# A change to a kernel

A Trainium2 kernel in Tile. Each change is traced through the code before it is run; then its result is given, and at the end why.

## The inputs

From the reference program:

~~~python
D_MODEL = 1024
BATCH = 1
SEQ = 512
DEPTH = 2
N_A = DEPTH // 2
N_B = DEPTH - N_A
GLA_HEADS = 4
GLA_QK = D_MODEL // 2
GLA_V = D_MODEL
GLA_HEAD_K = GLA_QK // GLA_HEADS
GLA_HEAD_V = GLA_V // GLA_HEADS
GATE_RANK = 16
GATE_TAU = 16.0
GLA_CHUNK = 64
GLA_IN = 2 * GLA_QK + 2 * GLA_V + GATE_RANK
SB_HEADS = 16
SB_HEAD_DIM = D_MODEL // SB_HEADS
BLOCK_Q = 128
D_FF = 4 * D_MODEL
DEEPNORM_ALPHA = (2.0 * DEPTH) ** 0.25
DEEPNORM_BETA = (8.0 * DEPTH) ** -0.25
LN_EPS = 1e-5
RMS_EPS = 1e-6
kernel_name = "yoco_gla_stickbreaking_deepnorm"
_drawn_inputs = setup_inputs
def setup_inputs(seed: int = 0) -> dict:
    key = jax.random.key(seed)
    ks = jax.random.split(key, 16)
    nrm = lambda k, shape, s: jax.random.normal(k, shape, jnp.float32) * s
    return {
        "x": nrm(ks[0], (BATCH, SEQ, D_MODEL), 1.0),
        "gla_w_in": nrm(ks[1], (N_A, D_MODEL, GLA_IN), D_MODEL ** -0.5),
        "gla_w_a2": nrm(ks[2], (N_A, GATE_RANK, GLA_QK), GATE_RANK ** -0.5),
        "gla_b_a": nrm(ks[3], (N_A, GLA_QK), 0.1),
        "gla_norm_g": 1.0 + nrm(ks[4], (N_A, GLA_HEAD_V), 0.02),
        "gla_w_o": nrm(ks[5], (N_A, GLA_V, D_MODEL), GLA_V ** -0.5 * DEEPNORM_BETA),
        "kv_w": nrm(ks[6], (D_MODEL, 2 * D_MODEL), D_MODEL ** -0.5),
        "sb_w_q": nrm(ks[7], (N_B, D_MODEL, D_MODEL), D_MODEL ** -0.5),
        "sb_w_o": nrm(ks[8], (N_B, D_MODEL, D_MODEL), D_MODEL ** -0.5 * DEEPNORM_BETA),
        "mlp_w_up": nrm(ks[9], (DEPTH, D_MODEL, D_FF), D_MODEL ** -0.5),
        "mlp_w_down": nrm(ks[10], (DEPTH, D_FF, D_MODEL), D_FF ** -0.5 * DEEPNORM_BETA),
        "ln_g": 1.0 + nrm(ks[11], (DEPTH, 2, D_MODEL), 0.02),
        "ln_b": nrm(ks[12], (DEPTH, 2, D_MODEL), 0.02),
    }
def setup_inputs(seed=0):
    import zlib
    import numpy as np
    out = dict(_drawn_inputs(seed))
    spreads = {}
    factors = {'gla_b_a': 6.289, 'gla_norm_g': 8.0}
    for name, (base, spread) in spreads.items():
        noise = np.random.default_rng([zlib.crc32(name.encode()), seed]).standard_normal(out[name].shape)
        drawn = base * np.exp(spread * noise) if base else spread * noise
        out[name] = __import__('jax').numpy.asarray(drawn.astype(out[name].dtype))
    for name, factor in factors.items():
        out[name] = (out[name] * factor).astype(out[name].dtype)
    return out
~~~

## The kernel

This version passes the check below.

~~~python
import math
from contextlib import ExitStack
import concourse.bass as bass
import concourse.tile as tile
from concourse import mybir
from concourse._compat import with_exitstack
F32 = mybir.dt.float32
F32R = mybir.dt.float32r
I32 = mybir.dt.int32
AF = mybir.ActivationFunctionType
ALU = mybir.AluOpType
P = 128
S = 512
D = 1024
NT = S // P
NK = D // P
DFF = 4096
QK = 512
HV = 256
GH = 4
RANK = 16
CH = 64
SBH = 16
DH = 64
ALPHA = 4.0 ** 0.25
LN_EPS = 1e-5
RMS_EPS = 1e-6
ZCAP = 40.0
@with_exitstack
def yoco_kernel(ctx: ExitStack, tc: tile.TileContext, x, gla_w_in, gla_w_a2, gla_b_a, gla_norm_g,
                gla_w_o, kv_w, sb_w_q, sb_w_o, mlp_w_up, mlp_w_down, ln_g, ln_b, out):
    nc = tc.nc
    x2 = x[0]
    out2 = out[0]
    w_in = gla_w_in[0]
    const = ctx.enter_context(tc.tile_pool(name="const", bufs=1))
    big = ctx.enter_context(tc.tile_pool(name="big", bufs=1))
    wts = ctx.enter_context(tc.tile_pool(name="wts", bufs=1))
    psp = ctx.enter_context(tc.tile_pool(name="psp", bufs=8, space=bass.MemoryType.PSUM))
    uid = [0]
    def nm(s):
        uid[0] += 1
        return f"{s}{uid[0]}"
    def bank():
        return psp.tile([P, 512], F32, tag="b", name=nm("ps"))
    def row_tile():
        return big.tile([P, D], F32, tag="h", bufs=4, name=nm("h"))
    def unit(dtype):
        return big.tile([P, 4, 512], dtype, tag="T", bufs=8, name=nm("T"))
    def split_piece(src, a):
        raw = wts.tile([P, 1024], F32, tag="raw", bufs=3, name=nm("raw"))
        nc.sync.dma_start(out=raw.rearrange("p (a b) -> p a b", a=a), in_=src)
        return split_tile(raw, a)
    def split_tile(raw, a):
        v = lambda w: w.rearrange("p (a b) -> p a b", a=a)
        hi = wts.tile([P, 1024], F32R, tag="hi", bufs=6, name=nm("hi"))
        nc.scalar.activation(hi, raw, AF.Copy)
        lo = wts.tile([P, 1024], F32R, tag="lo", bufs=6, name=nm("lo"))
        nc.vector.tensor_tensor(lo, raw, hi.bitcast(F32), op=ALU.subtract)
        return v(hi), v(lo)
    def block(w, r0, c0):
        return w[r0:r0 + 256, c0:c0 + 512].rearrange("(a p) c -> p a c", p=P)
    def pieces_512(w, r0, nkt, c0):
        got = []
        for kp in range(nkt // 2):
            hi, lo = split_piece(block(w, r0 + 256 * kp, c0), 2)
            got += [(hi[:, 0, :], lo[:, 0, :]), (hi[:, 1, :], lo[:, 1, :])]
        return got
    def piece_128(w, c0):
        hi, lo = split_piece(w[:, c0:c0 + 128].rearrange("(a p) c -> p a c", p=P), 8)
        return [(hi[:, k, :], lo[:, k, :]) for k in range(8)]
    def mm3(ps, a, b, first, last):
        nc.tensor.matmul(ps, lhsT=a[0], rhs=b[0], start=first, stop=False)
        nc.tensor.matmul(ps, lhsT=a[0], rhs=b[1], start=False, stop=False)
        nc.tensor.matmul(ps, lhsT=a[1], rhs=b[0], start=False, stop=last)
    def put(hi, lo, ps, keep=lambda ins: ins):
        keep(nc.scalar.activation(hi, ps, AF.Copy))
        keep(nc.vector.tensor_tensor(lo, ps, hi.bitcast(F32), op=ALU.subtract))
    class Split:
        def __init__(self, n=2):
            self.hi, self.lo = [], []
            for _ in range(n):
                self.grow()
        def grow(self):
            self.hi.append(unit(F32R))
            self.lo.append(unit(F32R))
        def k(self, kt, c0=0, cn=512):
            u, i = divmod(kt, 4)
            return self.hi[u][:, i, c0:c0 + cn], self.lo[u][:, i, c0:c0 + cn]
    def transpose_into(sp, u, t, src, **how):
        ps = bank()
        for i in range(4):
            nc.tensor.transpose(out=ps[:, 128 * i:128 * i + 128], in_=src[:, 128 * i:128 * i + 128], identity=ident)
        c = slice(128 * t, 128 * t + 128)
        put(sp.hi[u][:, :, c], sp.lo[u][:, :, c], ps.rearrange("p (a b) -> p a b", a=4), **how)
    nc.scalar.preload_act_table_set("natural_log_exp_and_others")
    def tri(pool, name, dtype, val, fill, pattern, op, mult, base=0):
        t = pool.tile([P, P], dtype, name=name)
        nc.gpsimd.memset(t, val)
        nc.gpsimd.affine_select(out=t, in_=t, pattern=pattern, compare_op=op, fill=fill, base=base,
                                channel_multiplier=mult)
        return t
    ident = tri(const, "ident", F32, 0.0, 1.0, [[-1, P]], ALU.not_equal, 1)
    mhalf = const.tile([P, GH * NT], F32, name="mhalf")
    nc.gpsimd.memset(mhalf, -0.5)
    def lnvec(l, i):
        g = const.tile([P, D], F32, tag="lng", name=nm("lng"))
        b = const.tile([P, D], F32, tag="lnb", name=nm("lnb"))
        nc.sync.dma_start(out=g, in_=ln_g[l, i].partition_broadcast(P))
        nc.sync.dma_start(out=b, in_=ln_b[l, i].partition_broadcast(P))
        return g, b
    def lncols(l, i):
        g = const.tile([P, NK], F32, tag="gcol", name=nm("gcol"))
        b = const.tile([P, NK], F32, tag="bcol", name=nm("bcol"))
        nc.sync.dma_start(out=g, in_=ln_g[l, i].rearrange("(k p) -> p k", p=P))
        nc.sync.dma_start(out=b, in_=ln_b[l, i].rearrange("(k p) -> p k", p=P))
        return g, b
    def small(n, tag):
        return const.tile([P, n], F32, tag=tag, bufs=2, name=nm(tag))
    class Rows:
        def __init__(self):
            self.h = row_tile()
            self.st = self.less = None
        def add(self, n, ps, first, last=False, op=ALU.add):
            h = self.h[:, 512 * n:512 * n + 512]
            if first:
                nc.vector.scalar_tensor_tensor(h, h, ALPHA, ps, op0=ALU.mult, op1=op)
            else:
                nc.vector.tensor_tensor(h, h, ps, op=op)
            if last:
                self.stat(n, h)
        def stat(self, n, h):
            if self.st is None:
                self.st = const.tile([P, 2, 6], F32, tag="bst", bufs=5, name=nm("bst"))
            nc.vector.bn_stats(out=self.st[:, n, :], in_=h)
        def stats(self):
            mv = small(2, "mv")
            nc.vector.bn_aggr(out=mv, in_=self.st)
            self.st = None
            ve = small(1, "ve")
            nc.vector.tensor_scalar(ve, mv[:, 1:2], LN_EPS, None, op0=ALU.add)
            rs = small(1, "rs")
            nc.gpsimd.tensor_tensor(rs, ve, mhalf[:, 0:1], op=ALU.pow)
            self.mean, self.rs = mv[:, 0:1], rs
        def centre(self):
            nc.vector.tensor_scalar(self.h, self.h, self.mean, self.rs, op0=ALU.subtract, op1=ALU.mult)
        def affine(self, vec):
            for v, op in zip(vec, (ALU.mult, ALU.add)):
                for n in range(2):
                    c = slice(512 * n, 512 * n + 512)
                    nc.vector.tensor_tensor(self.h[:, c], self.h[:, c], v[:, c], op=op)
        def stats_apart(self, work):
            room = work()
            junk = room[:, 0:D]
            total, less, squares, ve, rs = (room[:, D + 8 * i:D + 8 * i + 1] for i in range(5))
            nc.scalar.activation(junk, self.h, AF.Copy, accum_out=total)
            nc.vector.tensor_scalar(less, total, -1.0 / D, None, op0=ALU.mult)
            nc.scalar.activation(junk, self.h, AF.Square, bias=less, accum_out=squares)
            nc.vector.tensor_scalar(ve, squares, 1.0 / D, LN_EPS, op0=ALU.mult, op1=ALU.add)
            nc.gpsimd.tensor_tensor(rs, ve, mhalf[:, 0:1], op=ALU.pow)
            self.less, self.rs = less, rs
        def norm(self, vec, done, pieces):
            g, b = vec
            h = self.h
            if self.less is not None:
                nc.vector.scalar_tensor_tensor(h, h, self.less, g, op0=ALU.add, op1=ALU.mult)
            else:
                nc.vector.scalar_tensor_tensor(h, h, self.mean, g, op0=ALU.subtract, op1=ALU.mult)
            for c in pieces:
                nc.vector.scalar_tensor_tensor(h[:, c], h[:, c], self.rs, b[:, c], op0=ALU.mult, op1=ALU.add)
                done(c)
    def turn_affine(sp, u, t, src, cols, y):
        g, b = cols
        ps = bank()
        for i in range(4):
            nc.tensor.transpose(out=ps[:, 128 * i:128 * i + 128], in_=src[:, 128 * i:128 * i + 128], identity=ident)
        for i in range(4):
            k, c = 4 * u + i, slice(128 * i, 128 * i + 128)
            nc.scalar.activation(y[:, c], ps[:, c], AF.Identity, bias=b[:, k:k + 1], scale=g[:, k:k + 1])
        c = slice(128 * t, 128 * t + 128)
        put(sp.hi[u][:, :, c], sp.lo[u][:, :, c], y.rearrange("p (a b) -> p a b", a=4))
    def by_tiles(mm):
        for t in range(NT):
            mm(t)
            yield t
            if t > 0:
                yield ~(t - 1)
    def finish(steps, cols, hs, sp, work):
        def turn(t, work):
            for u in range(2):
                turn_affine(sp, u, t, hs[t].h[:, 512 * u:512 * u + 512], cols, work())
        rest = list(range(NT))
        for t in steps:
            if t < 0:
                turn(~t, work)
                rest.remove(~t)
            else:
                hs[t].stats()
                hs[t].centre()
        return [lambda work, t=t: turn(t, work) for t in rest]
    def rows(sp, t, pcs, ks):
        ps = bank()
        for i, k in enumerate(ks):
            mm3(ps, sp.k(k, 128 * t, 128), pcs[i], i == 0, i == len(ks) - 1)
        return ps
    def cols(sp, pcs, mid=None):
        ps = bank()
        for k in range(8):
            if mid:
                mid(k)
            mm3(ps, pcs[k], sp.k(k), k == 0, k == 7)
        return ps
    K8 = range(8)
    def seven(a1, a2, weights, pool, hs, fresh, norms=(), mid=None, ends=False):
        tt = nc.vector.tensor_tensor
        lo_t, hi_t = slice(0, 256), slice(256, 512)
        a11, a21, a12, a22 = a1[:, :, lo_t], a1[:, :, hi_t], a2[:, :, lo_t], a2[:, :, hi_t]
        bs = []
        def more(b, h, k, j):
            nc.gpsimd.dma_start(out=b.rearrange("p (a b) -> p a b", a=2), in_=weights(k, h, j), accum_op=ALU.add)
        for h in range(2):
            four_b = []
            for k, j, other in ((1, 1, (0, 1)), (0, 1, (0, 0)), (0, 0, None), (1, 0, None)):
                b = pool.tile([P, 1024], F32, tag="B", bufs=8, name=nm("B"))
                nc.sync.dma_start(out=b.rearrange("p (a b) -> p a b", a=2), in_=weights(k, h, j))
                if other:
                    more(b, h, *other)
                four_b.append(b)
            bs.append(four_b)
        def split_a(a):
            u = unit(F32R)
            put(u[:, :, lo_t], u[:, :, hi_t], a)
            return lambda k, s: (u[:, k, 128 * s:128 * s + 128], u[:, k, 256 + 128 * s:384 + 128 * s])
        def split_b(i):
            got = []
            for h in range(2):
                hi, lo = split_tile(bs[h][i], 2)
                got += [(hi[:, 0, :], lo[:, 0, :]), (hi[:, 1, :], lo[:, 1, :])]
            return got
        def plain_b(k, j):
            got = []
            for h in range(2):
                hi, lo = split_piece(weights(k, h, j), 2)
                got += [(hi[:, 0, :], lo[:, 0, :]), (hi[:, 1, :], lo[:, 1, :])]
            return got
        seen = set()
        ys, xs, zs = ([None, None] for _ in range(3))
        def add(s, banks, i, j, last=False):
            hs[2 * i + s].add(j, banks[s], fresh and (i, j, s) not in seen, last and 2 * i + s in norms,
                              ALU.subtract if j else ALU.add)
            seen.add((i, j, s))
        def part(s, a, b, banks, opens, closes):
            if opens:
                banks[s] = bank()
            for k in range(4):
                for x, y in ((0, 0), (0, 1), (1, 0)):
                    nc.tensor.matmul(banks[s], lhsT=a(k, s)[x], rhs=b[k][y],
                                     start=opens and (k, x, y) == (0, 0, 0),
                                     stop=closes and (k, x, y) == (3, 1, 0), skip_group_check=True)
        def product(a, b, banks, opens, closes, i, j, last=False):
            for s in range(2):
                part(s, a, b, banks, opens, closes)
                add(s, banks, i, j, last)
        s1, s2 = (lambda u: (u[:, :, lo_t], u[:, :, hi_t]))(unit(F32))
        product(split_a(a11), split_b(2), ys, True, False, 0, 0)
        second = split_a(a12), split_b(3)
        if mid:
            mid()
        minus = lambda out, a, b: nc.vector.scalar_tensor_tensor(out, a, -1.0, b, op0=ALU.mult, op1=ALU.subtract)
        tt(a21, a11, a21, op=ALU.subtract)
        seventh = split_a(a21)
        minus(s2, a21, a22)
        minus(s1, s2, a11)
        third = split_a(s1), split_b(1)
        for h, (b22, b12, b11, b21) in enumerate(bs):
            if ends:
                more(b11, h, 0, 1)
                more(b11, h, 1, 1)
            else:
                tt(b11, b22, b11, op=ALU.add)
        product(*second, xs, True, True, 0, 0, last=True)
        fourth = split_a(s2), split_b(2)
        product(*third, zs, True, False, 1, 1)
        minus(a12, a12, s2)
        for h, (b22, b12, b11, b21) in enumerate(bs):
            if ends:
                for k, j in ((0, 0), (0, 1), (1, 1)):
                    more(b21, h, k, j)
            else:
                tt(b21, b21, b11, op=ALU.add)
        product(*fourth, ys, False, False, 0, 1)
        p3, p7 = (split_a(a12), plain_b(1, 1)), (seventh, split_b(0))
        p4 = split_a(a22), split_b(3)
        for s in range(2):
            part(s, *p3, zs, False, True)
            add(s, zs, 0, 1, last=True)
            yield s
        for s in range(2):
            part(s, *p7, ys, False, False)
            add(s, ys, 1, 1, last=True)
            yield ~s
        for s in range(2):
            part(s, *p4, ys, False, True)
            add(s, ys, 1, 0, last=True)
            yield 2 + s
    gl = tc.tile_pool(name="gla", bufs=1, reuse_waits="tile")
    glp = gl.__enter__()
    gp = tc.tile_pool(name="gate", bufs=1, reuse_waits="tile")
    amask = tri(glp, "amask", I32, 1, 0.0, [[1, P]], ALU.is_ge, -1)
    normg = glp.tile([P, HV], F32, name="normg")
    cs = glp.tile([P, GH, S], F32, name="cs")
    ss = glp.tile([P, GH, NT], F32, name="ss")
    rstd = glp.tile([P, GH, NT], F32, name="rstd")
    gtp = gp.__enter__()
    onerow = gtp.tile([CH, 1], F32, name="onerow")
    nc.gpsimd.memset(onerow, 0.0)
    nc.gpsimd.affine_select(out=onerow, in_=onerow, pattern=[[0, 1]], compare_op=ALU.not_equal, fill=1.0,
                            base=-RANK, channel_multiplier=1)
    def gate_weights():
        wa_raw = gtp.tile([P, 8, RANK], F32, name="wa_raw")
        nc.sync.dma_start(out=wa_raw, in_=w_in[:, 2 * QK + 2 * D:].rearrange("(a p) c -> p a c", p=P))
        wa = gtp.tile([P, 8, P], F32R, name="wa")
        nc.gpsimd.memset(wa.bitcast(F32), 0.0)
        nc.scalar.activation(wa[:, :, 0:RANK], wa_raw, AF.Copy)
        nc.vector.tensor_tensor(wa[:, :, 32:32 + RANK], wa_raw, wa[:, :, 0:RANK].bitcast(F32), op=ALU.subtract)
        a2 = gtp.tile([P, QK], F32, name="a2")
        nc.gpsimd.memset(a2, 0.0)
        for o in (0, CH):
            nc.sync.dma_start(out=a2[o:o + RANK, :], in_=gla_w_a2[0])
            nc.sync.dma_start(out=a2[o + RANK:o + RANK + 1, :], in_=gla_b_a[0:1, :])
            nc.sync.dma_start(out=a2[o + 32:o + 32 + RANK, :], in_=gla_w_a2[0])
        a2_hi = gtp.tile([P, QK], F32R, name="a2_hi")
        a2_lo = gtp.tile([P, QK], F32R, name="a2_lo")
        put(a2_hi, a2_lo, a2)
        nc.sync.dma_start(out=normg, in_=gla_norm_g[0].partition_broadcast(P))
        return wa, a2_hi, a2_lo
    xs, pss = [row_tile() for _ in range(NT)], [bank() for _ in range(NT)]
    pcs = []
    xT = Split()
    vT = [(unit(F32R), unit(F32R)) for _ in range(2)]
    warm = bank()
    for i in range(9):
        nc.tensor.transpose(out=warm[:, :P], in_=ident, identity=ident)
    todo = []
    for u in range(2):
        for t in range(NT):
            nc.sync.dma_start(out=xs[t][:, 512 * u:512 * u + 512],
                              in_=x2[128 * t:128 * t + 128, 512 * u:512 * u + 512])
            if t % 2 == 0:
                trio = [wts.tile([P, 1024], dt, tag=tag, bufs=n, name=nm(tag))
                        for tag, dt, n in (("raw", F32, 3), ("hi", F32R, 6), ("lo", F32R, 6))]
            raw, hi, lo = (w[:, 512 * (t % 2):512 * (t % 2) + 512] for w in trio)
            k = 4 * u + t
            nc.sync.dma_start(out=raw, in_=w_in[128 * k:128 * k + 128, 2 * QK:2 * QK + 512])
            transpose_into(xT, u, t, xs[t][:, 512 * u:512 * u + 512], keep=tc.keep_in_program_order)
            put(hi, lo, raw, keep=tc.keep_in_program_order)
            pcs.append((hi, lo))
            if k == 5:
                wa, a2_hi, a2_lo = gate_weights()
            todo.append([(t, q) for q in range(4 * u, k)] + [(j, k) for j in range(t + 1)])
            for j, kk in todo.pop(0) if len(todo) > 1 else ():
                mm3(pss[j], xT.k(kk, 128 * j, 128), pcs[kk], kk == 0, kk == 7)
    for j, kk in todo.pop():
        mm3(pss[j], xT.k(kk, 128 * j, 128), pcs[kk], kk == 0, kk == 7)
    for t in range(NT):
        put(vT[0][0][:, t, :], vT[0][1][:, t, :], pss[t])
    gmask = gtp.tile([P, S], F32, name="gmask")
    nc.gpsimd.memset(gmask, 1.0)
    nc.gpsimd.memset(gmask.rearrange("p (c i) -> p c i", i=CH)[:, :, 0:1], 0.0)
    ps = bank()
    for k in range(8):
        xh, xl = xT.k(k)
        nc.tensor.matmul(ps, lhsT=wa[:, k, :], rhs=xh, start=(k == 0), stop=False)
        nc.tensor.matmul(ps, lhsT=wa[:, k, :], rhs=xl, start=False, stop=(k == 7))
    a1 = gtp.tile([P, S], F32R, name="a1")
    nc.scalar.activation(a1[:CH, :], ps[:CH, :], AF.Identity, bias=onerow)
    nc.vector.scalar_tensor_tensor(a1[CH:, :], ps[:CH, :], onerow, a1[:CH, :].bitcast(F32), op0=ALU.add,
                                   op1=ALU.subtract)
    pcs = pieces_512(w_in, 0, 8, 2 * QK + 512)
    for h in range(GH):
        ps = rows(xT, h, pcs, K8)
        put(vT[1][0][:, h, :], vT[1][1][:, h, :], ps)
        ps = bank()
        c = slice(128 * h, 128 * h + 128)
        nc.tensor.matmul(ps, lhsT=a2_hi[:, c], rhs=a1, start=True, stop=False)
        nc.tensor.matmul(ps, lhsT=a2_lo[:CH, c], rhs=a1[:CH, :], start=False, stop=True)
        e = gtp.tile([P, S], F32, tag="e", bufs=3, name=nm("e"))
        nc.vector.tensor_scalar(e, ps, -1.0, ZCAP, op0=ALU.mult, op1=ALU.min)
        nc.scalar.activation(e, e, AF.Exp)
        nc.scalar.activation(e, e, AF.Ln, bias=1.0)
        nc.vector.scalar_tensor_tensor(e, ps, -1.0, e, op0=ALU.mult, op1=ALU.max)
        nc.vector.tensor_tensor_scan(cs[:, h, :], gmask, e, 0.0, op0=ALU.mult, op1=ALU.add)
    os_ = [row_tile() for _ in range(NT)]
    gp.__exit__(None, None, None)
    hp = tc.tile_pool(name="heads", bufs=1, reuse_waits="tile")
    hdp = hp.__enter__()
    def g2(dtype=F32):
        return hdp.tile([P, 512], dtype, tag="g2", bufs=16, name=nm("g"))
    def halves(src, n=512):
        hi, lo = g2(F32R), g2(F32R)
        put(hi[:, :n], lo[:, :n], src[:, :n])
        return hi, lo
    c4 = lambda a: a.rearrange("p (t c i) -> p t c i", c=2, i=CH)
    class Head:
        def __init__(self, h):
            self.h = h
        def decays(self):
            h = self.h
            b = cs[:, h, :]
            b3 = b.rearrange("p (c i) -> p c i", i=CH)
            last = b3[:, :, CH - 1:CH]
            self.e1, self.e2, self.e3 = g2(), g2(), g2()
            nc.vector.tensor_tensor(self.e3.rearrange("p (c i) -> p c i", i=CH), b3,
                                    last.broadcast_to([P, 8, CH]), op=ALU.subtract)
            nc.scalar.activation(self.e2, b, AF.Exp, scale=1.0 / 16.0)
            nc.scalar.activation(self.e3, self.e3, AF.Exp, scale=1.0 / 16.0)
            nc.scalar.activation(self.e1, b, AF.Exp, scale=-1.0 / 16.0)
            dec = hdp.tile([P, NT, 2], F32, tag="dec", bufs=2, name=nm("dec"))
            nc.scalar.activation(dec.rearrange("p a (b o) -> p (a b) o", o=1), last, AF.Exp, scale=-1.0 / 16.0)
            self.dec2 = hdp.tile([P, NT, 1], F32, tag="dec2", bufs=2, name=nm("dec2"))
            nc.vector.tensor_tensor(self.dec2, dec[:, :, 0:1], dec[:, :, 1:2], op=ALU.mult)
            self.fq = hdp.tile([P, NT, 2, 1], F32, tag="fq", bufs=2, name=nm("fq"))
            self.fk = hdp.tile([P, NT, 2, 1], F32, tag="fk", bufs=2, name=nm("fk"))
            nc.gpsimd.memset(self.fq, 1.0)
            nc.gpsimd.memset(self.fk, 1.0)
            nc.gpsimd.tensor_copy(out=self.fq[:, :, 1, :], in_=dec[:, :, 0:1])
            nc.gpsimd.tensor_copy(out=self.fk[:, :, 0, :], in_=dec[:, :, 1:2])
        def keys(self):
            ps = cols(xT, piece_128(w_in, QK + 128 * self.h))
            self.kd, self.ke, self.k2 = self.e2, self.e3, g2()
            nc.vector.tensor_tensor(self.ke, ps, self.e3, op=ALU.mult)
            nc.vector.tensor_tensor(self.kd, ps, self.e2, op=ALU.mult)
            nc.vector.tensor_tensor(c4(self.k2), c4(self.ke), self.fk.broadcast_to([P, NT, 2, CH]), op=ALU.mult)
        def queries(self):
            ps = cols(xT, piece_128(w_in, 128 * self.h))
            self.qd, self.q2 = self.e1, g2()
            nc.vector.scalar_tensor_tensor(self.qd, ps, 128.0 ** -0.5, self.e1, op0=ALU.mult, op1=ALU.mult)
            nc.vector.tensor_tensor(c4(self.q2), c4(self.qd), self.fq.broadcast_to([P, NT, 2, CH]), op=ALU.mult)
            self.q2 = halves(self.q2)
        def scores(self):
            kd, qd, ke = self.kd, self.qd, self.ke
            kps = bank()
            for t in range(NT - 1):
                c = slice(128 * t, 128 * t + 128)
                nc.tensor.transpose(out=kps[:, c], in_=self.k2[:, c], identity=ident)
            self.kr = halves(kps, 384)
            aps = bank()
            for t in range(NT):
                c = slice(128 * t, 128 * t + 128)
                nc.tensor.matmul(aps[:, c], lhsT=kd[:, c], rhs=qd[:, c], start=True, stop=True)
                nc.tensor.matmul(aps[0:CH, 128 * t + CH:128 * t + 128], lhsT=ke[:, 128 * t:128 * t + CH],
                                 rhs=qd[:, 128 * t + CH:128 * t + 128], start=True, stop=True)
            att = g2()
            nc.gpsimd.memset(att, 0.0)
            nc.vector.copy_predicated(att.rearrange("p (t c) -> p t c", t=NT),
                                      amask.unsqueeze(1).broadcast_to([P, NT, P]),
                                      aps.rearrange("p (t c) -> p t c", t=NT))
            self.att = halves(att)
        def outputs(self):
            h = self.h
            vc = 256 * (h % 2)
            v = lambda t: tuple(w[:, t, vc:vc + HV] for w in vT[h // 2])
            part = lambda w, t: tuple(a[:, 128 * t:128 * t + 128] for a in w)
            sts, splits = [None], [None]
            for t in range(NT - 1):
                ups = bank()[:, :HV]
                mm3(ups, part(self.kr, t), v(t), True, True)
                st = hdp.tile([P, HV], F32, tag="state", bufs=4, name=nm("state"))
                if t == 0:
                    nc.vector.tensor_copy(out=st, in_=ups)
                else:
                    nc.vector.scalar_tensor_tensor(st, sts[t], self.dec2[:, t, :], ups, op0=ALU.mult, op1=ALU.add)
                sts.append(st)
                splits.append([hdp.tile([P, HV], F32R, tag="split", bufs=6, name=nm("split")) for _ in range(2)])
                put(*splits[-1], st)
            for t in range(NT):
                ops = bank()[:, :HV]
                mm3(ops, part(self.att, t), v(t), True, t == 0)
                if t > 0:
                    mm3(ops, part(self.q2, t), splits[t], False, True)
                junk = hdp.tile([P, HV], F32, tag="junk", bufs=2, name=nm("junk"))
                nc.scalar.activation(junk, ops, AF.Square, accum_out=ss[:, h, t:t + 1])
                nc.vector.tensor_tensor(os_[t][:, HV * h:HV * h + HV], ops, normg, op=ALU.mult)
            nc.vector.tensor_scalar(ss[:, h, :], ss[:, h, :], 1.0 / HV, RMS_EPS, op0=ALU.mult, op1=ALU.add)
            nc.gpsimd.tensor_tensor(rstd[:, h, :], ss[:, h, :], mhalf[:, :NT], op=ALU.pow)
    heads = [Head(h) for h in range(GH)]
    heads[0].decays()
    heads[0].keys()
    heads[0].queries()
    for h in range(1, GH):
        heads[h].decays()
        heads[h].keys()
        heads[h - 1].scores()
        heads[h].queries()
        heads[h - 1].outputs()
    onT = []
    def gate(t, n, pcs):
        ps = rows(xT, t, pcs, K8)
        sg = sgs()
        nc.scalar.activation(sg, ps, AF.Silu)
        for j in range(2):
            h = 2 * n + j
            c = slice(HV * h, HV * h + HV)
            nc.vector.scalar_tensor_tensor(os_[t][:, c], os_[t][:, c], rstd[:, h, t:t + 1],
                                           sg[:, HV * j:HV * j + HV], op0=ALU.mult, op1=ALU.mult)
    def turn_gated(t, n):
        ps = bank()
        for i in range(4):
            c = slice(128 * i, 128 * i + 128)
            nc.tensor.transpose(out=ps[:, c], in_=os_[t][:, 512 * n + 128 * i:512 * n + 128 * i + 128], identity=ident)
        nc.scalar.activation(onT[n][:, :, 128 * t:128 * t + 128], ps.rearrange("p (a b) -> p a b", a=4), AF.Copy)
    pcs = pieces_512(w_in, 0, 8, 2 * QK + D)
    heads[3].scores()
    sgs = g2
    gate(0, 0, pcs)
    heads[3].outputs()
    hp.__exit__(None, None, None)
    op = tc.tile_pool(name="gated", bufs=1, reuse_waits="tile")
    opp = op.__enter__()
    def sgs():
        return opp.tile([P, 512], F32, tag="sg", bufs=4, name=nm("sg"))
    onT.append(unit(F32))
    for t in (1, 2, 3):
        gate(t, 0, pcs)
        turn_gated(t - 1, 0)
    pcs = pieces_512(w_in, 0, 8, 2 * QK + D + 512)
    onT.append(unit(F32))
    gate(0, 1, pcs)
    turn_gated(3, 0)
    for t in (1, 2, 3):
        gate(t, 1, pcs)
        turn_gated(t - 1, 1)
    tc.keep_in_program_order(nc.scalar.preload_act_table_set("sigmoid_and_others"))
    hs = [Rows() for _ in range(NT)]
    for t in range(NT):
        nc.sync.dma_start(out=hs[t].h, in_=x2[128 * t:128 * t + 128, :])
    vec, vcols = lnvec(0, 0), lncols(0, 0)
    steps = seven(*onT, lambda k, h, j: block(gla_w_o[0], 512 * k + 256 * h, 512 * j), opp, hs, True, norms=range(NT),
                  mid=lambda: turn_gated(3, 1), ends=True)
    hT = Split()
    late = finish(steps, vcols, hs, hT, sgs)
    op.__exit__(None, None, None)
    gl.__exit__(None, None, None)
    NG = DFF // 512
    def mlp(l, hT, late, vec, done):
        ml = tc.tile_pool(name=nm("mlp"), bufs=1, reuse_waits="tile")
        mlp_ = ml.__enter__()
        def four():
            return mlp_.tile([P, 4, 512], F32, tag="s2", bufs=3, name=nm("s2"))
        def work(n=1):
            return four()[:, 0:n, :].rearrange("p a b -> p (a b)")
        def up(g):
            pcs = pieces_512(mlp_w_up[l], 0, 8, 512 * g)
            pss = [bank() for _ in range(4)]
            for c0, cn in ((0, 256), (256, 256)) if g == 0 else ((0, 512),):
                steps = [(k, f) for k in range(6) for f in range(4)] + [(k, f) for f in range(4) for k in (6, 7)]
                for k, f in steps:
                    if g == 0 and c0 == f == 0 and (k == 5 or k == 4 and len(late) > 1):
                        late.pop(0)(work)
                    mm3(pss[f][:, c0:c0 + cn], tuple(w[:, 128 * f:128 * f + 128] for w in pcs[k]),
                        hT.k(k, c0, cn), k == 0, k == 7)
            s2 = four()
            for f in range(4):
                nc.scalar.activation(s2[:, f, :], pss[f], AF.Relu)
                if g < NG - 2:
                    nc.vector.tensor_tensor(s2[:, f, :], pss[f], s2[:, f, :], op=ALU.mult)
                else:
                    nc.scalar.activation(s2[:, f, :], s2[:, f, :], AF.Square)
            return s2
        def down(g, **how):
            return seven(*sq[g:g + 2], lambda k, h, j: block(mlp_w_down[l], 512 * (g + k) + 256 * h, 512 * j), mlp_,
                         hs, g == 0, **how)
        sq = [up(0), up(1)]
        for h in hs:
            h.affine(vec)
        for g in range(0, NG - 2, 2):
            sq.append(up(g + 2))
            for _ in down(g):
                pass
            sq.append(up(g + 3))
        steps = down(NG - 2, norms=range(NT) if l == 0 else (2, 3), ends=True)
        got = done(steps, work)
        ml.__exit__(None, None, None)
        return got
    h2T = Split(0)
    def done0(steps, work):
        h2T.grow()
        h2T.grow()
        return finish(steps, lncols(0, 1), hs, h2T, work)
    late = mlp(0, hT, late, vec, done0)
    sbx = tc.tile_pool(name="sb", bufs=1, reuse_waits="tile")
    sbp = sbx.__enter__()
    low = tri(sbp, "low", F32, 0.0, -1.0e30, [[-1, P]], ALU.is_gt, 1)
    begin = sbp.tile([P, 6 * P], F32, name="begin")
    nc.gpsimd.memset(begin, 0.0)
    nc.gpsimd.memset(begin[:, 511:512], 1.0)
    begins = (begin[:, 0:512], begin[:, 128:640], begin[:, 256:768])
    kls = [sbp.tile([P, 2, S], F32R, name=f"kl{i}") for i in range(2)]
    for kl in kls:
        nc.gpsimd.memset(kl[DH:P, 0, :].bitcast(F32), 0.0)
        nc.gpsimd.memset(kl[0:DH, 1, :].bitcast(F32), 0.0)
    def chain():
        return sbp.tile([P, S], F32, tag="w", bufs=6, name=nm("w"))
    vs = [unit(F32), unit(F32)]
    for n in range(2):
        pcs = pieces_512(kv_w, 0, 8, D + 512 * n)
        for t in range(NT):
            nc.scalar.activation(vs[n][:, t, :], rows(h2T, t, pcs, K8), AF.Copy)
            if late:
                late.pop(0)(chain)
    A0, A1 = slice(0, DH), slice(DH, P)
    HALVES = ((A0, A1), (A1, A0))
    class Pair:
        def __init__(self, p):
            self.p = p
        def keys(self):
            ps = cols(h2T, piece_128(kv_w, P * self.p))
            self.kh = sbp.tile([P, 2, S], F32R, tag="kh", bufs=2, name=nm("kh"))
            self.kl = kls[self.p % 2]
            for a, (own, other) in enumerate(HALVES):
                nc.scalar.activation(self.kh[own, a, :], ps[own, :], AF.Copy)
                nc.vector.tensor_tensor(self.kl[own, a, :], ps[own, :], self.kh[own, a, :].bitcast(F32),
                                        op=ALU.subtract)
                nc.gpsimd.tensor_copy(out=self.kh[other, a, :], in_=self.kh[own, a, :])
        def queries(self, mid=None):
            ps = cols(h2T, piece_128(sb_w_q[0], P * self.p), mid)
            self.qs = sbp.tile([P, 2, S], F32R, tag="qs", bufs=2, name=nm("qs"))
            for a, (own, other) in enumerate(HALVES):
                nc.scalar.activation(self.qs[own, a, :], ps[own, :], AF.Copy, scale=DH ** -0.5)
                nc.vector.scalar_tensor_tensor(self.qs[other, a, :], ps[own, :], DH ** -0.5,
                                               self.qs[own, a, :].bitcast(F32), op0=ALU.mult, op1=ALU.subtract)
        def weights(self):
            self.ws = []
            for kind, segs in ((0, ((0, 3, 0),)), (1, ((0, 2, 0), (0, 0, 384))), (0, ((1, 3, 0),)),
                               (1, ((1, 2, 0), (1, 0, 384))), (2, ((0, 1, 0), (1, 1, 256)))):
                z = bank()
                for a, i, f in segs:
                    q = self.qs[:, a, P * i:P * i + P]
                    n = P * (i + 1)
                    for k, end in ((self.kh, False), (self.kl, True)):
                        nc.tensor.matmul(z[:, f:f + n], lhsT=q, rhs=k[:, a, 0:n], start=not end, stop=end)
                z4 = z.rearrange("p (b c) -> p b c", c=P)
                last = (z4[:, 3:4, :], z4[:, 2:4, :], z4[:, 1::2, :])[kind]
                nc.vector.tensor_tensor(last, last, low.unsqueeze(1).broadcast_to([P, last.shape[1], P]), op=ALU.add)
                r = sbp.tile([P, S + 1], F32, tag="r", bufs=3, name=nm("r"))
                w = chain()
                nc.gpsimd.memset(r[:, S:S + 1], 1.0)
                rb = r[:, 0:S]
                nc.scalar.activation(rb, z, AF.Sigmoid, scale=-1.0)
                nc.scalar.activation(w, z, AF.Sigmoid)
                down = rb[:, ::-1]
                nc.vector.tensor_tensor_scan(down, down, begins[kind][:, ::-1], 1.0, op0=ALU.mult, op1=ALU.max)
                nc.gpsimd.tensor_tensor(w, w, r[:, 1:S + 1], op=ALU.mult)
                self.ws.append((segs, w))
        def turn(self):
            self.wt = [sbp.tile([P, 13 * P], F32, tag="wt", bufs=2, name=nm("wt")) for _ in range(2)]
            for segs, w in self.ws:
                ps = bank()
                for b in range(4):
                    nc.tensor.transpose(out=ps[:, P * b:P * b + P], in_=w[:, P * b:P * b + P], identity=ident)
                for a, i, f in segs:
                    wt = self.wt[a]
                    base = wt[:, P * i:P * i + P]
                    to = bass.AP(base.tensor, base.offset, [list(base.ap[0]), [3 * P, i + 1], [1, P]])
                    nc.scalar.activation(to, ps[:, f:f + P * (i + 1)].rearrange("p (a b) -> p a b", b=P), AF.Copy)
                yield
        def outputs(self, hi, lo):
            ops = bank()
            for j in range(NT):
                n = P * (NT - j)
                for a in range(2):
                    hd = 2 * self.p + a
                    nc.tensor.matmul(ops[HALVES[a][0], P * j:512],
                                     lhsT=vs[hd // 8][:, j, DH * (hd % 8):DH * (hd % 8) + DH],
                                     rhs=self.wt[a][:, 512 * j:512 * j + n], start=(j == 0), stop=(j == NT - 1),
                                     skip_group_check=True)
            put(hi, lo, ops)
    NP = SBH // 2
    TAKE = {4: 2, 5: 1, 6: 1, 7: 1}
    pairs = [Pair(p) for p in range(NP)]
    oA = Split(1)
    parts = [(oA.hi[0][:, i, :], oA.lo[0][:, i, :]) for i in range(4)]
    vec, vcols = lnvec(0, 1), lncols(1, 0)
    pairs[0].keys()
    pairs[0].queries()
    pairs[1].keys()
    pairs[0].weights()
    pairs[1].queries()
    for p in range(NP):
        if p + 2 < NP:
            pairs[p + 2].keys()
            made = pairs[p].turn()
            pairs[p + 2].queries(lambda k: [next(made, None) for _ in range(TAKE.get(k, 0))])
        else:
            n = p - (NP - 2)
            pcs = pieces_512(sb_w_o[0], 0, 4, 512 * n)
            for t in range(NT):
                hs[t].add(n, rows(oA, t, pcs, range(4)), True)
                if t == 2:
                    for _ in pairs[p].turn():
                        pass
        if p + 1 < NP:
            pairs[p + 1].weights()
        if 1 <= p <= NT:
            hs[p - 1].affine(vec)
        if p in (4, 6):
            u = unit(F32R)
            parts += [(u[:, i, :], u[:, 2 + i, :]) for i in range(2)]
        pairs[p].outputs(*parts[p])
    pcs = [pieces_512(sb_w_o[0], 512, 4, 512 * n) for n in range(2)]
    h3T = Split()
    vec = lnvec(1, 0)
    def part2(t):
        c = slice(P * t, P * t + P)
        pss = [bank(), bank()]
        for n, k in ((0, 0), (0, 1), (0, 2), (1, 0), (0, 3), (1, 1), (1, 2), (1, 3)):
            mm3(pss[n], tuple(o[:, c] for o in parts[4 + k]), pcs[n][k], k == 0, k == 3)
        for n in range(2):
            hs[t].add(n, pss[n], False, True)
    late = finish(by_tiles(part2), vcols, hs, h3T, chain)
    sbx.__exit__(None, None, None)
    def done1(steps, work):
        vec = lnvec(1, 1)
        def store(t, c):
            nc.sync.dma_start(out=out2[128 * t:128 * t + 128, c], in_=hs[t].h[:, c])
        for t in steps:
            if t < 0:
                continue
            if t < 2:
                hs[t].stats_apart(lambda: work(4))
            else:
                hs[t].stats()
            cuts = (0, 1024) if t < NT - 1 else (0, 512, 768, 1024)
            hs[t].norm(vec, lambda c: store(t, c), [slice(*c) for c in zip(cuts, cuts[1:])])
    mlp(1, h3T, late, vec, done1)
_INS = ['x', 'gla_w_in', 'gla_w_a2', 'gla_b_a', 'gla_norm_g', 'gla_w_o', 'kv_w', 'sb_w_q', 'sb_w_o',
        'mlp_w_up', 'mlp_w_down', 'ln_g', 'ln_b']
_OUTS = [((1, 512, 1024), 'float32')]
def kernel(**inputs):
    import numpy as _np
    import concourse.bacc as _bacc
    import concourse.tile as _tile
    from concourse import mybir as _mybir
    from concourse.bass_utils import run_bass_kernel_spmd as _run
    nc = _bacc.Bacc("TRN2", target_bir_lowering=False, num_devices=1)
    arrays, args = {}, []
    for name in _INS:
        a = _np.ascontiguousarray(inputs[name])
        arrays[f"in_{name}_dram"] = a
        args.append(nc.dram_tensor(f"in_{name}_dram", a.shape, _mybir.dt.from_np(a.dtype), kind="ExternalInput").ap())
    for i, (shape, dtype) in enumerate(_OUTS):
        dt = _mybir.dt.from_np(_np.dtype(dtype))
        args.append(nc.dram_tensor(f"out_{i}_dram", shape, dt, kind="ExternalOutput").ap())
    with _tile.TileContext(nc) as tc:
        yoco_kernel(tc, *args)
    r = _run(nc, [arrays], core_ids=[0])
    got = tuple(r.results[0][f"out_{i}_dram"] for i in range(len(_OUTS)))
    return got[0]
~~~

## The check

Each version is built for the chip and then run in the instruction-level simulator with its race detector on. The run must end, and the outputs must be finite and agree with the reference within bounds. A version can fail by a data race, a semaphore race, a deadlock, NaN or inf, wrong values, a read of memory that it has not written, or a refusal by the build. The simulator fills memory that was never written with NaN and refuses most reads of bytes that still belong to an earlier tile. Tile gives a tile its slot at its first write; tiles of one tag take their slots in the order in which the code first writes them, while other ready work may be reordered; a deadlock over slots is found when the kernel is built.

## Change 1, to the kernel above

~~~diff
--- before.py
+++ after.py
@@ -163,9 +163,10 @@
             g, b = vec
             h = self.h
             if self.less is not None:
-                nc.vector.scalar_tensor_tensor(h, h, self.less, g, op0=ALU.add, op1=ALU.mult)
+                first = nc.vector.scalar_tensor_tensor(h, h, self.less, g, op0=ALU.add, op1=ALU.mult)
             else:
-                nc.vector.scalar_tensor_tensor(h, h, self.mean, g, op0=ALU.subtract, op1=ALU.mult)
+                first = nc.vector.scalar_tensor_tensor(h, h, self.mean, g, op0=ALU.subtract, op1=ALU.mult)
+            tc.keep_in_program_order(first)
             for c in pieces:
                 nc.vector.scalar_tensor_tensor(h[:, c], h[:, c], self.rs, b[:, c], op0=ALU.mult, op1=ALU.add)
                 done(c)
@@ -211,6 +212,7 @@
             mm3(ps, pcs[k], sp.k(k), k == 0, k == 7)
         return ps
     K8 = range(8)
+    A0, A1 = slice(0, 64), slice(64, P)
     def seven(a1, a2, weights, pool, hs, fresh, norms=(), mid=None, ends=False):
         tt = nc.vector.tensor_tensor
         lo_t, hi_t = slice(0, 256), slice(256, 512)
@@ -358,6 +360,8 @@
             if k == 5:
                 wa, a2_hi, a2_lo = gate_weights()
             todo.append([(t, q) for q in range(4 * u, k)] + [(j, k) for j in range(t + 1)])
+            for i in range((10, 4)[k] if k < 2 else 0):
+                nc.tensor.transpose(out=warm[:, :P], in_=ident, identity=ident)
             for j, kk in todo.pop(0) if len(todo) > 1 else ():
                 mm3(pss[j], xT.k(kk, 128 * j, 128), pcs[kk], kk == 0, kk == 7)
     for j, kk in todo.pop():
@@ -383,7 +387,7 @@
         ps = bank()
         c = slice(128 * h, 128 * h + 128)
         nc.tensor.matmul(ps, lhsT=a2_hi[:, c], rhs=a1, start=True, stop=False)
-        nc.tensor.matmul(ps, lhsT=a2_lo[:CH, c], rhs=a1[:CH, :], start=False, stop=True)
+        nc.tensor.matmul(ps, lhsT=a2_lo[:, c], rhs=a1, start=False, stop=True)
         e = gtp.tile([P, S], F32, tag="e", bufs=3, name=nm("e"))
         nc.vector.tensor_scalar(e, ps, -1.0, ZCAP, op0=ALU.mult, op1=ALU.min)
         nc.scalar.activation(e, e, AF.Exp)
@@ -447,14 +451,15 @@
             aps = bank()
             for t in range(NT):
                 c = slice(128 * t, 128 * t + 128)
-                nc.tensor.matmul(aps[:, c], lhsT=kd[:, c], rhs=qd[:, c], start=True, stop=True)
-                nc.tensor.matmul(aps[0:CH, 128 * t + CH:128 * t + 128], lhsT=ke[:, 128 * t:128 * t + CH],
-                                 rhs=qd[:, 128 * t + CH:128 * t + 128], start=True, stop=True)
+                early, later = slice(128 * t, 128 * t + CH), slice(128 * t + CH, 128 * t + 128)
+                for rows_, w, a, b in ((A0, kd, early, early), (A1, kd, later, later), (A0, ke, early, later)):
+                    nc.tensor.matmul(aps[rows_, b], lhsT=w[:, a], rhs=qd[:, b], start=True, stop=True)
             att = g2()
             nc.gpsimd.memset(att, 0.0)
-            nc.vector.copy_predicated(att.rearrange("p (t c) -> p t c", t=NT),
-                                      amask.unsqueeze(1).broadcast_to([P, NT, P]),
-                                      aps.rearrange("p (t c) -> p t c", t=NT))
+            for rows_, b in ((A0, slice(0, P)), (A1, slice(CH, P))):
+                v = lambda w: w[rows_, :].rearrange("p (t c) -> p t c", t=NT)[:, :, b]
+                nc.vector.copy_predicated(v(att), amask[rows_, b].unsqueeze(1).broadcast_to([64, NT, b.stop - b.start]),
+                                          v(aps))
             self.att = halves(att)
         def outputs(self):
             h = self.h
@@ -562,7 +567,7 @@
             s2 = four()
             for f in range(4):
                 nc.scalar.activation(s2[:, f, :], pss[f], AF.Relu)
-                if g < NG - 2:
+                if g < NG - 2 or f % 2:
                     nc.vector.tensor_tensor(s2[:, f, :], pss[f], s2[:, f, :], op=ALU.mult)
                 else:
                     nc.scalar.activation(s2[:, f, :], s2[:, f, :], AF.Square)
@@ -608,7 +613,6 @@
             nc.scalar.activation(vs[n][:, t, :], rows(h2T, t, pcs, K8), AF.Copy)
             if late:
                 late.pop(0)(chain)
-    A0, A1 = slice(0, DH), slice(DH, P)
     HALVES = ((A0, A1), (A1, A0))
     class Pair:
         def __init__(self, p):
@@ -650,7 +654,7 @@
                 nc.scalar.activation(w, z, AF.Sigmoid)
                 down = rb[:, ::-1]
                 nc.vector.tensor_tensor_scan(down, down, begins[kind][:, ::-1], 1.0, op0=ALU.mult, op1=ALU.max)
-                nc.gpsimd.tensor_tensor(w, w, r[:, 1:S + 1], op=ALU.mult)
+                (nc.vector if kind == 2 else nc.gpsimd).tensor_tensor(w, w, r[:, 1:S + 1], op=ALU.mult)
                 self.ws.append((segs, w))
         def turn(self):
             self.wt = [sbp.tile([P, 13 * P], F32, tag="wt", bufs=2, name=nm("wt")) for _ in range(2)]
@@ -676,7 +680,7 @@
                                      skip_group_check=True)
             put(hi, lo, ops)
     NP = SBH // 2
-    TAKE = {4: 2, 5: 1, 6: 1, 7: 1}
+    TAKE = {4: 1, 5: 1, 6: 1, 7: 1}
     pairs = [Pair(p) for p in range(NP)]
     oA = Split(1)
     parts = [(oA.hi[0][:, i, :], oA.lo[0][:, i, :]) for i in range(4)]
@@ -691,14 +695,16 @@
             pairs[p + 2].keys()
             made = pairs[p].turn()
             pairs[p + 2].queries(lambda k: [next(made, None) for _ in range(TAKE.get(k, 0))])
+            for _ in made:
+                pass
         else:
             n = p - (NP - 2)
             pcs = pieces_512(sb_w_o[0], 0, 4, 512 * n)
+            made = pairs[p].turn()
             for t in range(NT):
                 hs[t].add(n, rows(oA, t, pcs, range(4)), True)
-                if t == 2:
-                    for _ in pairs[p].turn():
-                        pass
+                for _ in range((0, 1, 2, 2)[t]):
+                    next(made, None)
         if p + 1 < NP:
             pairs[p + 1].weights()
         if 1 <= p <= NT:
@@ -723,15 +729,18 @@
         vec = lnvec(1, 1)
         def store(t, c):
             nc.sync.dma_start(out=out2[128 * t:128 * t + 128, c], in_=hs[t].h[:, c])
+        def norm(t):
+            cuts = (0, 1024) if t < NT - 1 else (0, 512, 768, 1024)
+            hs[t].norm(vec, lambda c: store(t, c), [slice(*c) for c in zip(cuts, cuts[1:])])
         for t in steps:
             if t < 0:
-                continue
-            if t < 2:
+                norm(~t)
+            elif t < 2:
                 hs[t].stats_apart(lambda: work(4))
             else:
                 hs[t].stats()
-            cuts = (0, 1024) if t < NT - 1 else (0, 512, 768, 1024)
-            hs[t].norm(vec, lambda c: store(t, c), [slice(*c) for c in zip(cuts, cuts[1:])])
+        norm(2)
+        norm(3)
     mlp(1, h3T, late, vec, done1)
 _INS = ['x', 'gla_w_in', 'gla_w_a2', 'gla_b_a', 'gla_norm_g', 'gla_w_o', 'kv_w', 'sb_w_q', 'sb_w_o',
         'mlp_w_up', 'mlp_w_down', 'ln_g', 'ln_b']
~~~

### Trace

1. The hunks, in order.
- `norm`: the first vector op is named and kept in program order; tile `h`, scalars `less`/`mean`.
- `A0, A1` = 0:64, 64:128 defined earlier.
- 14 more transposes into the `warm` bank (tag "b", 8 slots) at k=0,1.
- Gate matmul: `a2_lo[:, c]` against all 128 partitions of `a1`.
- `scores`: three 64×64 matmuls per t into `aps`; two `copy_predicated` into `att`.
- `up`: odd f squared on VectorE for g=6,7.
- The old `A0, A1` line is removed.
- `weights`: kind 2 multiply moves to VectorE.
- `TAKE[4]` 2→1; `made` drained after `queries`; turns for p=6,7 spread over t.
- `done1`: `norm` for rows 0,1 runs at the negative yields, rows 2,3 after the loop; tags "s2", "mv", "rs".

2. `A0`/`A1`. DH=64, so the values equal the removed ones, and they are defined before `scores` and `HALVES`. No code in between rebinds them.

3. Warm bank. Are 8 slots enough while `warm` lives longer? At k=0,1 the live banks are `warm`, one or two transpose banks and `pss[0]` (first written at k=1). `warm` has no reader and is released after its last write, at k=1. That is at most 4 live banks. The transposes read only `ident`, and their TensorE neighbours write other banks.

4. Gate matmul. `put(a2_hi, a2_lo, a2)` writes all 128 partitions, and `a2` is memset to 0 first. `a1[:CH]` and `a1[CH:]` are both written. Rows 64..127 of `a2_lo` hold the low part of the weights and `a1[CH:]` holds the low part of the activations. The added term is lo×lo, which makes the product more exact. Row 80: `a1` lo is (0+1)−1=0. No unwritten byte is read.

5. `scores` values. For t=0: early=0:64, later=64:128. The writes are `aps[0:64, 0:64]` (kd early · qd early), `aps[64:128, 64:128]` (kd later · qd later) and `aps[0:64, 64:128]` (ke early · qd later). For t=3 the columns are 384:448 and 448:512, with the same pattern. The old full matmul gave the two diagonal blocks, and its upper-right block was overwritten by the ke matmul. The three kept blocks are therefore identical.
Do the flags interfere? Every matmul has `start=True, stop=True`. The Trainium skill, "PSUM — Partial Sum Buffer", states that a first matmul clears bits and not data, and then overwrites. Nothing accumulates here, so the earlier blocks keep their data. The same page warns about different row tiles writing one bank. Here `lhsT` and `rhs` span partitions 0..127 each time, so there is one row tile. The outputs start at partition 0 or 64, which are column tiles. An output at partition 64 is a legal tile start.

6. `scores` reads. The block `aps[64:128, 128t:128t+64]` is no longer written. Is it read? The first copy reads `aps[0:64]`, columns 0:128 of each t, written by the first and third matmul. The second reads `aps[64:128]` with `b = slice(CH, P)`, columns 64:128 of each t, written by the second matmul. The unwritten block is skipped. In `att` it stays 0 from `memset(att, 0.0)`, which is what the mask (column ≥ partition) gave before. The shapes agree: [64,4,128], then [64,4,64]. Output, mask and source all start at partition 64 in the second copy, so the SBUF operands share a start partition. Only `aps` is in PSUM.

7. `up`. For g=6,7 and f=1,3: `pss[f] * relu(pss[f])` equals relu squared. The instruction has one PSUM input, and it reads `s2[:, f]` written by the Relu, so it follows ScalarE's read of that bank.

8. Kind 2 multiply. `w` and `r[:, 1:S+1]` are SBUF tiles starting at partition 0. `r[:, S]` comes from the GpSimd memset and `r[:, 1:S]` from the scan; both are tile dependencies. The operands are legal on VectorE.

9. Turns for p<6. `turn` has 5 yields. `TAKE` sums to 4, and `for _ in made` issues the fifth before `weights()` of p+1 and `outputs` of p. Tag "w" (6 slots) sees the same order as before: five reads, then five new tiles. During `queries` one bank is held and turn banks come and go.

10. Turns for p=6,7. The counts (0,1,2,2) sum to 5, so all five bodies are issued; each `yield` ends a body. `self.wt` is allocated at the first `next` (t=1). The two "wt" slots were last read by `outputs` of p−1, issued in the previous trip. `pcs` uses 2 hi and 2 lo slots of 6, and turns take none.

11. `done1` order. The yields are 0, 1, ~0, ~1, 2, 3, with `~0 = -1`. Is row s complete at yield s? `hs[0+s]` gets `add(…,0,0)` twice and `add(…,0,1)` twice, the last just before `yield s`. `stats_apart` follows, and `norm(0)` and `norm(1)` come at -1 and -2. No later add touches rows 0,1: the adds after use i=1, rows 2,3. Each row is normed and stored once.

12. Does "s2" (3 slots) deadlock? The slots hold sq[6], sq[7] and one more. sq[6] is last read by `split_a(s1)`'s input `minus(s1, s2, a11)` and `minus(s2, a21, a22)`, and sq[7] by `split_a(a22)` in `p4`. All of these are issued before the first yield. Room 0 and room 1 then take two slots that are free or become free. `less` and `rs` of row 0 stay live until `norm(0)`, and room 1 need not reuse room 0's slot. Even if it did, `norm(0)` does not depend on room 1, although in-order queues could matter; two other slots free up first, so this does not arise.

13. Small tags. `small` uses `bufs=2`. `stats()` for rows 2 and 3 take "mv", "ve" and "rs" twice, so exactly 2 are live until `norm(2)` and `norm(3)`. The earlier ones were released by `centre`. "bst" has 5 slots for 2 tiles. A third `stats()` before a norm would block, but none exists: rows 0,1 use `stats_apart`.

14. `keep_in_program_order(first)`. Its definition is not among the printed lines. In code order the kept ops run norm 0, 1, 2, 3, and each one's inputs (`less`, `mean`, `g`) are written earlier in code. An edge along program order only points backward, so, slot waits apart, it adds no cycle. `first` is the builder's return value, the same kind of value `put` hands to `keep` for a vector instruction.

15. Weighing. No certain fault turned up. The riskiest new access is the second `copy_predicated` on the partly written `aps` bank. It is closed by `(A1, slice(CH, P))`, which limits the read to the block the second matmul writes. Next come the exactly full "mv"/"rs" tags, which fit at two of two, and the unseen ordering helper. The version is expected to build, run and agree with the reference.

Verdict before the run: it passes the check (chance of passing: 85 in 100).

### Result

The version passed the check.

## Why change 1 passed

A near version read memory that it had not written, or went out of bounds:

~~~text
RuntimeError: Attempt to read data for psum tensor ps101_705 (id: 27) accessed memory that's potentially conflicting with
  - ps57_475 (line 45, id: 19)
~~~

From that version to this one:

~~~diff
--- before.py
+++ after.py
@@ -457,7 +457,8 @@
             att = g2()
             nc.gpsimd.memset(att, 0.0)
-            nc.vector.copy_predicated(att.rearrange("p (t c) -> p t c", t=NT),
-                                      amask.unsqueeze(1).broadcast_to([P, NT, P]),
-                                      aps.rearrange("p (t c) -> p t c", t=NT))
+            for rows_, b in ((A0, slice(0, P)), (A1, slice(CH, P))):
+                v = lambda w: w[rows_, :].rearrange("p (t c) -> p t c", t=NT)[:, :, b]
+                nc.vector.copy_predicated(v(att), amask[rows_, b].unsqueeze(1).broadcast_to([64, NT, b.stop - b.start]),
+                                          v(aps))
             self.att = halves(att)
         def outputs(self):
~~~

The easiest place to break was the read of `aps` in `scores`. The three 64×64 matmuls leave partitions 64..127, columns 128t..128t+63 unwritten for t=0..3. The pair `(A1, slice(CH, P))` limits the lower copy to columns 64..127 of each t, the block that `(A1, kd, later, later)` writes. `memset(att, 0.0)` supplies the zeros for the skipped block.

The near version kept the whole-bank read `aps.rearrange("p (t c) -> p t c", t=NT)`, which covers those four blocks. Its message refuses a read of `ps101_705` as conflicting with `ps57_475`. Counting the calls of `nm` makes ps101 the `aps` of `heads[0]`, and ps57 the `rows(xT, h, pcs, K8)` bank of h=2 in the gate loop, eight `bank()` calls earlier on a tag of 8 slots. The kernel before change 1, which passes, has the same full read. There the matmul into `aps[:, c]` wrote all 128×128 elements of each t first.

The deciding rule is the check's, shown by the message: most reads of bytes a tile has not written are refused, this `copy_predicated`'s among them. A zero in `amask` did not excuse the read. The Trainium skill, "PSUM — Partial Sum Buffer", differs: unwritten bytes keep old data and stay readable. `amask` is 0 on that block, so the near version would likely be right on a chip (not run).

The trace in hindsight. Step 6 decided it: it found the unwritten block of `aps` and the slice that skips it, which is the line the near version lacked.

Step 13 is false for one tag. "exactly 2 are live until `norm(2)` and `norm(3)`" holds for "mv" and "rs" only. Each "ve" is last read by the `pow` inside `stats`, and `norm` never reads it.

Step 14 rested on the unprinted definition of `keep_in_program_order`. The pass settles that doubt, the "s2" slot question of step 12 and the two-of-two fit of "mv" and "rs", for the build and the simulator only.

To carry over. When one matmul that fills a PSUM region is replaced by smaller block matmuls, list the partition and column blocks now written and check that every later read of that tile, a masked `copy_predicated` included, stays inside them.
